# A change to a kernel

A Trainium2 kernel in Tile. Each change is traced through the code before it is run; then its result is given, and at the end why.

## The inputs

From the reference program:

~~~python
D_MODEL = 2048
BATCH = 1
SEQ = 256
DEPTH = 2
A_WIDTH = D_MODEL // 2
A_HEADS = 8
A_HEAD_DIM = A_WIDTH // A_HEADS
GMLP_CHUNK = 128
B_WIDTH = D_MODEL // 2
B_HEAD_DIM = 128
B_HEADS = B_WIDTH // B_HEAD_DIM
HGRN_CHUNK = 64
C_HEAD_DIM = 128
C_HEADS = D_MODEL // C_HEAD_DIM
ATTN_BLOCK = 128
FFN_HIDDEN = ((8 * D_MODEL // 3 + 255) // 256) * 256
CONV_WIDTH = 3
RMS_EPS = 1e-6
N_AB = (DEPTH + 1) // 2
N_C = DEPTH // 2
AB_IN = 2 * A_WIDTH + 4 * B_WIDTH
C_IN = 4 * D_MODEL + C_HEADS
kernel_name = "hybrid_gmlp_hgrn2_fox_convffn"
_drawn_inputs = setup_inputs
def setup_inputs(seed: int = 0) -> dict:
    key = jax.random.key(seed)
    ks = jax.random.split(key, 20)
    f32 = jnp.float32
    def dense(k, shape, fan_in):
        return jax.random.normal(k, shape, f32) * (fan_in ** -0.5)
    def gain(k, shape):
        return 1.0 + 0.02 * jax.random.normal(k, shape, f32)
    def small(k, shape, s=0.02):
        return s * jax.random.normal(k, shape, f32)
    return {
        "x": jax.random.normal(ks[0], (BATCH, SEQ, D_MODEL), f32),
        "mix_norm": gain(ks[1], (DEPTH, D_MODEL)),
        "ab_w_in": dense(ks[2], (N_AB, D_MODEL, AB_IN), D_MODEL),
        "ab_sp_w": dense(ks[3], (N_AB, A_HEADS, GMLP_CHUNK, GMLP_CHUNK), GMLP_CHUNK),
        "ab_sp_b": small(ks[4], (N_AB, A_HEADS, GMLP_CHUNK)),
        "ab_v_norm": gain(ks[5], (N_AB, A_WIDTH)),
        "hgrn_gamma": small(ks[6], (DEPTH + 1, B_WIDTH)),
        "hgrn_o_norm": gain(ks[7], (N_AB, B_HEAD_DIM)),
        "ab_w_out": dense(ks[8], (N_AB, A_WIDTH + B_WIDTH, D_MODEL), A_WIDTH + B_WIDTH),
        "c_w_in": dense(ks[9], (N_C, D_MODEL, C_IN), D_MODEL),
        "c_b_f": small(ks[10], (N_C, C_HEADS), 0.1),
        "c_q_norm": gain(ks[11], (N_C, C_HEAD_DIM)),
        "c_k_norm": gain(ks[12], (N_C, C_HEAD_DIM)),
        "c_w_out": dense(ks[13], (N_C, D_MODEL, D_MODEL), D_MODEL),
        "ffn_norm": gain(ks[14], (DEPTH, D_MODEL)),
        "ffn_w_up": dense(ks[15], (DEPTH, D_MODEL, 2 * FFN_HIDDEN), D_MODEL),
        "ffn_conv_w": dense(ks[16], (DEPTH, CONV_WIDTH, 2 * FFN_HIDDEN), CONV_WIDTH),
        "ffn_conv_b": small(ks[17], (DEPTH, 2 * FFN_HIDDEN)),
        "ffn_w_down": dense(ks[18], (DEPTH, FFN_HIDDEN, D_MODEL), FFN_HIDDEN),
    }
def setup_inputs(seed=0):
    import zlib
    import numpy as np
    out = dict(_drawn_inputs(seed))
    spreads = {}
    factors = {'ab_sp_b': 5.729,
     'ab_v_norm': 7.688,
     'hgrn_gamma': 8.0,
     'hgrn_o_norm': 5.718,
     'c_b_f': 5.06,
     'c_q_norm': 8.0,
     'c_k_norm': 8.0,
     'ffn_norm': 2.862,
     'ffn_conv_b': 3.042}
    for name, (base, spread) in spreads.items():
        noise = np.random.default_rng([zlib.crc32(name.encode()), seed]).standard_normal(out[name].shape)
        drawn = base * np.exp(spread * noise) if base else spread * noise
        out[name] = __import__('jax').numpy.asarray(drawn.astype(out[name].dtype))
    for name, factor in factors.items():
        out[name] = (out[name] * factor).astype(out[name].dtype)
    return out
~~~

## The kernel

This version passes the check below.

~~~python
from contextlib import ExitStack
import concourse.bass as bass
import concourse.tile as tile
from concourse import mybir
from concourse._compat import with_exitstack
F32 = mybir.dt.float32
F32R = mybir.dt.float32r
AF = mybir.ActivationFunctionType
ALU = mybir.AluOpType
AX = mybir.AxisListType
P = 128
S = 256
D = 2048
KT = D // P
NH = 8
CH = 16
HID = 5632
HT = HID // P
GRP = 11
EPS = 1e-6
LEVELS = (64, 32, 16, 8, 4, 2, 1)
NL = len(LEVELS)
MCOLS = (NL + 2) * P
C_MIX, C_FFN, C_GAM = 0, 32, 64
C_ON, C_VN, C_QN, C_KN, C_BF = 88, 89, 97, 98, 99
C_CW = 100
C_CB = C_CW + 2 * 3 * 2 * HT
NPP = C_CB + 2 * 2 * HT
K_ID, K_TRI, K_CM, K_MSK = 0, 128, 256, 384
NK = K_MSK + NL * 64
LNEXP = "natural_log_exp_and_others"
TABLE = {AF.Ln: LNEXP, AF.Exp: LNEXP, AF.Sigmoid: "sigmoid_and_others",
         AF.Gelu: "gelu_and_others", AF.Silu: "silu_and_others"}
@with_exitstack
def tile_trunk(ctx: ExitStack, tc: tile.TileContext, x, pp_d, cst_d, mlev_d,
               w_v, w_f, w_g, w_i, w_q, w_u, w_abo, w_cf, w_cqkv, w_cg, w_co, w_up, w_dn, spw_d, spb_d, out):
    nc = tc.nc
    V, SC, PE = nc.vector, nc.scalar, nc.tensor
    cp = ctx.enter_context(tc.tile_pool(name="cp", bufs=1))
    wp = ctx.enter_context(tc.tile_pool(name="wp", bufs=4))
    apool = ctx.enter_context(tc.tile_pool(name="ap", bufs=KT))
    tp = ctx.enter_context(tc.tile_pool(name="tp", bufs=2))
    pm = ctx.enter_context(tc.tile_pool(name="pm", bufs=3, space=bass.MemoryType.PSUM))
    px = ctx.enter_context(tc.tile_pool(name="px", bufs=1, space=bass.MemoryType.PSUM))
    count = [0]
    def nm(base):
        count[0] += 1
        return f"{base}_{count[0]}"
    xT = []
    xload = []
    for c0, n in ((0, 2), (2, 2), (4, 4), (8, 4), (12, 4)):
        t = cp.tile([P, n, S], F32, tag=f"x{c0}", name=f"x{c0}")
        xload.append((t, c0, n))
        xT += [t[:, i] for i in range(n)]
    pp = cp.tile([P, NPP], F32, tag="pp", name="pp")
    cst = cp.tile([P, NK], F32, tag="cst", name="cst")
    ones = cp.tile([P, P], F32, tag="ones", name="ones")
    eps = cp.tile([P, 1], F32, tag="eps", name="eps")
    one1 = cp.tile([P, 1], F32, tag="one1", name="one1")
    SC.dma_start(pp[:, 0:C_CW], pp_d[:, 0:C_CW])
    for t, c0, n in xload:
        SC.dma_start(t, x[:, c0:c0 + n, :])
    V.memset(ones, 1.0)
    V.memset(eps, EPS)
    V.memset(one1, 1.0)
    ident = cst[:, K_ID:K_ID + P]
    order = mybir.DependencyInfo(mybir.DependencyClass.NoSync, mybir.DependencyReason.DATA)
    epoch = {"set": None, "load": None, "ops": []}
    def act(out_, in_, func, **kw):
        name = TABLE.get(func)
        if name is not None and name != epoch["set"]:
            ld = SC.preload_act_table_set(name)
            for o in epoch["ops"]:
                tc.add_manual_dep(ld.ins, o.ins.name, order, reason="table order")
            epoch.update(set=name, load=ld, ops=[ld])
        r = SC.activation(out_, in_, func, **kw)
        if name is not None:
            tc.add_manual_dep(r.ins, epoch["load"].ins.name, order, reason="table order")
            epoch["ops"].append(r)
        return r
    def bank(tag="px"):
        n = nm(tag)
        return px.tile([P, 512], F32, tag=tag, name=n, bufs=banks[tag])
    banks = {"px": 5}
    flight, queue = [], []
    def tick():
        while queue and len(flight) < depth[0]:
            flight.append(queue.pop(0))
        for g in list(flight):
            if next(g, flight) is flight:
                flight.remove(g)
    depth = [2]
    def drain():
        while flight or queue:
            tick()
    def weights(src, n):
        w = wp.tile([P, n], F32, tag="w", name=nm("w"), bufs=4)
        nc.sync.dma_start(w, src)
        wh = wp.tile([P, n], F32R, tag="wh", name=nm("wh"), bufs=3)
        SC.activation(wh, w, AF.Copy)
        wl = wp.tile([P, n], F32R, tag="wl", name=nm("wl"), bufs=3)
        V.tensor_tensor(wl, w, wh.bitcast(F32), ALU.subtract)
        return wh, wl
    def project(wsrc, acts, chunks=(8, 8), k0=0):
        ps = pm.tile([P, 512], F32, tag="pm", name=nm("pm"))
        nk = sum(chunks)
        done = 0
        for c in chunks:
            lo = (k0 + done) * P
            tick()
            wh, wl = weights(wsrc[:, lo:lo + c * P], c * P)
            for k in range(c):
                a = acts[done + k]
                first, last = done + k == 0, done + k == nk - 1
                PE.matmul(ps, wh[:, k * P:(k + 1) * P], a,
                          start=first, stop=False, skip_group_check=True)
                PE.matmul(ps[:, S:2 * S], wl[:, k * P:(k + 1) * P], a[:, 0:S],
                          start=False, stop=last, skip_group_check=True)
            done += c
        return ps
    def project_tok(wsrc, norm, feed=False):
        ps = [pm.tile([P, 512], F32, tag="pm", name=nm("pm")) for _ in range(2)]
        k = 0
        for c in ((1, 1) + (2,) * 7 if feed else (2,) * 8):
            if feed:
                for i in range(c):
                    norm.feed_split(k + i)
            tick()
            wh, wl = weights(wsrc[:, k * 512:(k + c) * 512], c * 512)
            for T in range(2):
                for i in range(c):
                    a = norm.a[k + i]
                    ah, al = a[:, T * P:(T + 1) * P], a[:, S + T * P:S + (T + 1) * P]
                    h, l = (t[:, i * 512:(i + 1) * 512] for t in (wh, wl))
                    PE.matmul(ps[T], ah, h, start=k + i == 0, stop=False)
                    PE.matmul(ps[T], ah, l, start=False, stop=False)
                    PE.matmul(ps[T], al, h, start=False, stop=k + i == KT - 1)
            if feed:
                for i in range(c):
                    norm.feed_square(k + i)
            k += c
        return ps
    def fold(ps):
        t = tp.tile([P, S], F32, tag="ev", name=nm("ev"), bufs=3)
        SC.activation(t, ps[:, S:2 * S], AF.Copy)
        V.tensor_tensor(t, ps[:, 0:S], t, ALU.add)
        return t
    def project_norm(wsrc, acts, R, out=None):
        t = fold(project(wsrc, acts))
        if out is None:
            out = t
        V.tensor_tensor(out, t, R, ALU.mult)
        return out
    def split(dst, src, gain=None):
        if gain is None:
            SC.activation(dst[:, 0:S], src, AF.Copy)
            V.tensor_tensor(dst[:, S:2 * S], src, dst[:, 0:S].bitcast(F32), ALU.subtract)
        else:
            SC.activation(dst[:, 0:S], src, AF.Copy, scale=gain)
            V.scalar_tensor_tensor(dst[:, S:2 * S], src, gain, dst[:, 0:S].bitcast(F32),
                                   ALU.mult, ALU.subtract)
    def rsq(dst, src, n):
        tag = "sq" if dst.shape[-1] == S else f"rm{len(dst.shape)}{dst.shape[-1]}"
        m = tp.tile(list(dst.shape), F32, tag=tag, name=nm("rm"))
        t = tp.tile(list(dst.shape), F32, tag=tag, name=nm("rt"))
        V.tensor_scalar(m, src, 1.0 / n, EPS, ALU.mult, ALU.add)
        act(dst, m, AF.Ln)
        act(dst, dst, AF.Exp, scale=-0.5)
        V.scalar_tensor_tensor(t, dst, -0.5, dst, ALU.mult, ALU.mult)
        V.tensor_tensor(t, t, m, ALU.mult)
        V.scalar_tensor_tensor(dst, t, 1.5, dst, ALU.add, ALU.mult)
    def sumsq(dst, src, sq):
        V.tensor_tensor(sq, src, src, ALU.mult)
        V.tensor_reduce(dst, sq.rearrange("p (h d) -> p h d", d=P), AX.X, ALU.add)
    class Norm:
        def __init__(self, col):
            self.col = col
            self.a = [None] * KT
            self.acc = cp.tile([P, S], F32, tag="acc", name=nm("acc"), bufs=2)
            self.n = 0
        def feed_split(self, k):
            a = apool.tile([P, 512], F32R, tag="a", name=nm("a"), bufs=KT)
            split(a, xT[k], pp[:, self.col + k:self.col + k + 1])
            self.a[k] = a
        def feed_square(self, k):
            if self.n == 0:
                SC.activation(self.acc, xT[k], AF.Square)
            else:
                sq = tp.tile([P, S], F32, tag="sq", name=nm("sq"))
                SC.activation(sq, xT[k], AF.Square)
                V.tensor_tensor(self.acc, self.acc, sq, ALU.add)
            self.n += 1
        def feed(self, k):
            self.feed_split(k)
            self.feed_square(k)
        def finish(self, tok=False):
            ps = bank()
            PE.matmul(ps[:, 0:S], ones, self.acc, start=True, stop=True)
            R = cp.tile([P, S], F32, tag="R", name=nm("R"), bufs=2)
            rsq(R, ps[:, 0:S], D)
            if not tok:
                return R
            p2 = bank()
            for T in range(2):
                PE.matmul(p2[:, 2 * T:2 * T + 2], self.acc[:, T * P:(T + 1) * P], ones[:, 0:2],
                          start=True, stop=True)
            Rt = cp.tile([P, 2], F32, tag="Rt", name=nm("Rt"), bufs=2)
            rsq(Rt, p2[:, 0:4].rearrange("p (t two) -> p t two", two=2)[:, :, 0], D)
            return R, Rt
    def add_x(m, ps):
        t = tp.tile([P, S], F32, tag="ev", name=nm("ev"), bufs=3)
        SC.activation(t, ps[:, S:2 * S], AF.Copy)
        V.tensor_tensor(xT[m], xT[m], ps[:, 0:S], ALU.add)
        V.tensor_tensor(xT[m], xT[m], t, ALU.add)
    def mixer_ab(norm):
        es = ExitStack()
        hp = es.enter_context(tc.tile_pool(name="hp", bufs=1))
        def quad(n):
            return hp.tile([P, 512], F32R, tag="two", name=nm(n), bufs=2 * NH + 1)
        def keep(n):
            return hp.tile([P, S], F32, tag="keep", name=nm(n), bufs=3 * NH)
        gv = []
        for g in range(2):
            ps = project_tok(w_v[g], norm, feed=g == 0)
            if g == 0:
                R, Rt = norm.finish(tok=True)
            v = hp.tile([P, 2, 512], F32, tag="tok", name=nm("gv"), bufs=2)
            for T in range(2):
                act(v[:, T], ps[T], AF.Gelu, scale=Rt[:, T:T + 1])
            gv.append(v)
        A = norm.a
        SC.dma_start(cst, cst_d)
        wt = hp.tile([P, 2, NH, P], F32, tag="QK", name="wt", bufs=2)
        SC.dma_start(wt[:, 0], spw_d)
        SC.dma_start(wt[:, 1], spb_d.partition_broadcast(P))
        M = hp.tile([P, MCOLS], F32R, tag="M", name="M")
        mst = hp.tile([P, MCOLS], F32, tag="QK", name="mst", bufs=2)
        SC.dma_start(mst, mlev_d)
        SC.dma_start(pp[:, C_CW:NPP], pp_d[:, C_CW:NPP])
        V.tensor_copy(M, mst)
        V.tensor_tensor(wt[:, 0], wt[:, 0], cst[:, K_TRI:K_TRI + P].unsqueeze(1)
                        .to_broadcast([P, NH, P]), ALU.mult)
        ss = hp.tile([P, 4 * NH], F32, tag="ss", name="ss")
        for g in range(2):
            for T in range(2):
                i = (2 * g + T) * 4
                j = hp.tile([P, 512], F32, tag="smk", name=nm("junk"), bufs=1)
                sumsq(ss[:, i:i + 4], gv[g][:, T], j)
        rsq(ss[:, 0:2 * NH], ss[:, 0:2 * NH], P)
        for g in range(2):
            for T in range(2):
                i = (2 * g + T) * 4
                v4 = gv[g][:, T].rearrange("p (h d) -> p h d", d=P)
                V.tensor_tensor(v4, v4, ss[:, i:i + 4].unsqueeze(2).to_broadcast([P, 4, P]), ALU.mult)
        mg = []
        for h in range(NH):
            ps = bank()
            for c in range(2):
                d0 = (h % 4) * P
                PE.matmul(ps[:, c * P:(c + 1) * P], gv[h // 4][:, c, d0:d0 + P], wt[:, 0, h],
                          start=True, stop=True)
            m = keep("mg")
            V.scalar_tensor_tensor(m.rearrange("p (c t) -> p c t", c=2),
                                   ps[:, 0:S].rearrange("p (c t) -> p c t", c=2),
                                   pp[:, C_VN + h:C_VN + h + 1],
                                   wt[:, 1, h].unsqueeze(1).to_broadcast([P, 2, P]),
                                   ALU.mult, ALU.add)
            mg.append(m)
        gam = pp[:, C_GAM:C_GAM + 3 * NH]
        gm = hp.tile([P, 4 * NH], F32, tag="gm", name="gm")
        mx, sm_, lb, omlb = (gm[:, i * NH:(i + 1) * NH] for i in range(4))
        ge = hp.tile([P, 3 * NH], F32, tag="ge", name="ge")
        g3 = [gam[:, i * NH:(i + 1) * NH] for i in range(3)]
        e3 = [ge[:, i * NH:(i + 1) * NH] for i in range(3)]
        V.tensor_tensor(mx, g3[0], g3[1], ALU.max)
        V.tensor_tensor(mx, mx, g3[2], ALU.max)
        for i in range(3):
            V.tensor_tensor(e3[i], g3[i], mx, ALU.subtract)
        act(ge, ge, AF.Exp)
        V.tensor_tensor(omlb, e3[1], e3[2], ALU.add)
        V.tensor_tensor(sm_, omlb, e3[0], ALU.add)
        V.reciprocal(sm_, sm_)
        V.tensor_tensor(omlb, omlb, sm_, ALU.mult)
        V.tensor_tensor(lb, e3[0], sm_, ALU.mult)
        V.tensor_scalar(lb, lb, 2.0 ** -63, None, ALU.max)
        lf, kq, sg = [], [], []
        for h in range(NH):
            z = project_norm(w_f[h], A, R)
            l = keep("lf")
            t = hp.tile([P, 2, S], F32, tag="two", name=nm("kq"), bufs=2 * NH + 1)
            act(l, z, AF.Sigmoid)
            act(t[:, 0], z, AF.Sigmoid, scale=-1.0)
            V.tensor_scalar(t[:, 0], t[:, 0], omlb[:, h:h + 1], None, ALU.mult)
            lf.append(l)
            kq.append(t)
        for h in range(NH):
            act(lf[h], lf[h], AF.Ln, bias=lb[:, h:h + 1], scale=omlb[:, h:h + 1])
        yB = [None] * KT
        def hgrn(h, itok):
            l, t = lf[h], kq[h]
            d0 = (h % 4) * P
            ps = bank()
            for T in range(2):
                PE.transpose(ps[:, T * P:(T + 1) * P], l[:, T * P:(T + 1) * P], ident)
            lh = hp.tile([P, S], F32R, tag="lh", name=nm("lh"), bufs=1)
            ll = hp.tile([P, S], F32R, tag="ll", name=nm("ll"), bufs=1)
            SC.activation(lh, ps[:, 0:S], AF.Copy)
            V.tensor_tensor(ll, ps[:, 0:S], lh.bitcast(F32), ALU.subtract)
            yield
            E = hp.tile([P, 8, S], F32, tag="QK", name=nm("E"), bufs=2)
            st = hp.tile([P, 2, P], F32, tag="st", name=nm("st"), bufs=2)
            for T in range(2):
                tt = slice(T * P, (T + 1) * P)
                for b in range(2):
                    mo = T * P + b * 512
                    dps = bank("pd")
                    PE.matmul(dps, lh[:, tt], M[:, mo:mo + 512], start=True, stop=False)
                    PE.matmul(dps, ll[:, tt], M[:, mo:mo + 512], start=False, stop=True)
                    d3 = dps.rearrange("p (l t) -> p l t", t=P)
                    l0 = T + 4 * b
                    n = min(4, 8 - l0)
                    act(E[:, l0:l0 + n, tt], d3[:, 0:n], AF.Exp)
                    if n < 4:
                        act(E[:, 0, tt], d3[:, 3], AF.Exp)
                if T == 0:
                    dg = bank()
                    for T2 in range(2):
                        t2 = slice(T2 * P, (T2 + 1) * P)
                        PE.matmul(dg[:, t2], t[:, 0, t2], t[:, 1, t2], start=True, stop=True)
                    V.tensor_tensor(st, dg[:, 0:S].rearrange("p (a b) -> p a b", a=2),
                                    ident.unsqueeze(1).to_broadcast([P, 2, P]), ALU.mult)
                    yield
            for li, n in enumerate((P,) + LEVELS):
                ev = E[:, li].rearrange("p (b two n) -> p b two n", two=2, n=n)
                src = t.rearrange("p a s -> p (a s)")
                src = bass.AP(src.tensor, src.offset, [list(src.ap[0]), [2 * n, P // n],
                                                       [S + n, 2], [1, n]])
                V.tensor_tensor(ev, ev, src, ALU.mult)
            yield
            yield
            smk = hp.tile([P, NL * P], F32, tag="smk", name=nm("smk"), bufs=1)
            stv = st.rearrange("p a b -> p (a b)")
            for c0, c1 in ((0, 4), (4, NL)):
                sps = bank()
                for li in range(c0, c1):
                    n = LEVELS[li]
                    for T in range(2):
                        tt = slice(T * P, (T + 1) * P)
                        qv = E[:, 1 + li, tt].rearrange("p (b two n) -> p b two n",
                                                        two=2, n=n)[:, :, 1, :]
                        o0 = (li - c0) * P + T * 64
                        PE.matmul(sps[:, o0:o0 + 64], E[:, 1 + li, tt], qv, start=True, stop=True)
                if c0 == 0:
                    xps = bank()
                    PE.matmul(xps[:, 0:P], E[:, 0, 0:P], E[:, 0, P:S], start=True, stop=True)
                    s128 = hp.tile([P, P], F32, tag="s128", name=nm("s128"), bufs=2)
                    SC.activation(s128, xps[:, 0:P], AF.Copy)
                w = (c1 - c0) * P
                msk = cst[:, K_MSK + c0 * 64:K_MSK + c1 * 64].rearrange("p (l t) -> p l t", t=64)
                V.tensor_tensor(
                    smk[:, c0 * P:c1 * P].rearrange("p (l a t) -> p l a t", a=2, t=64),
                    sps[:, 0:w].rearrange("p (l a t) -> p l a t", a=2, t=64),
                    msk.unsqueeze(2).to_broadcast([P, c1 - c0, 2, 64]), ALU.mult)
                for li in range(c0, c1):
                    n = LEVELS[li]
                    sv = stv.rearrange("p (b two n) -> p b two n", two=2, n=n)[:, :, 1, :]
                    V.tensor_tensor(sv, sv, smk[:, li * P:(li + 1) * P].rearrange(
                        "p (b n) -> p b n", n=n), ALU.add)
            yield
            yield
            op = bank()
            i0, i1 = (itok[:, T, d0:d0 + P] for T in range(2))
            PE.matmul(op[:, 0:P], st[:, 0], i0, start=True, stop=True)
            PE.matmul(op[:, P:S], s128, i0, start=True, stop=False)
            PE.matmul(op[:, P:S], st[:, 1], i1, start=False, stop=True)
            so = hp.tile([P, 2], F32, tag="so", name=nm("so"), bufs=2)
            ot = hp.tile([P, 2, P], F32, tag="ot", name=nm("ot"), bufs=2)
            for T in range(2):
                SC.activation(ot[:, T], op[:, T * P:(T + 1) * P], AF.Square,
                              accum_out=so[:, T:T + 1])
            rsq(so, so, P)
            for T in range(2):
                SC.activation(ot[:, T], op[:, T * P:(T + 1) * P], AF.Copy, scale=so[:, T:T + 1])
            yield
            tps = bank()
            for T in range(2):
                PE.transpose(tps[:, T * P:(T + 1) * P], ot[:, T], ident)
            SC.activation(l, tps[:, 0:S], AF.Copy, scale=pp[:, C_ON:C_ON + 1])
        for h in range(NH):
            if h % 4 == 0:
                ps = project_tok(w_i[h // 4], norm)
                itok = hp.tile([P, 2, 512], F32, tag="tok", name=nm("itok"), bufs=2)
                for T in range(2):
                    SC.activation(itok[:, T], ps[T], AF.Copy, scale=Rt[:, T:T + 1])
            project_norm(w_q[h], A, R, kq[h][:, 1])
            queue.append(hgrn(h, itok))
            sg.append(project_norm(w_g[h], A, R, keep("sg")))
        todo = []
        for h in range(NH):
            z = hp.tile([P, S], F32, tag="zu", name=nm("zu"), bufs=6)
            project_norm(w_u[h], A, R, z)
            todo.append((h, z))
            if h == NH - 1:
                drain()
            if queue or flight:
                continue
            if sg:
                sig = []
                for b in range(NH):
                    s = hp.tile([P, S], F32, tag="zu", name=nm("sig"), bufs=6)
                    act(s, sg[b], AF.Sigmoid)
                    V.tensor_tensor(s, s, sg[b], ALU.mult)
                    V.tensor_tensor(s, s, lf[b], ALU.mult)
                    yB[8 + b] = quad("yb")
                    split(yB[8 + b], s)
                sg = []
            for b, z in todo:
                act(z, z, AF.Gelu)
                V.tensor_tensor(z, z, mg[b], ALU.mult)
                yB[b] = quad("ya")
                split(yB[b], z)
            todo = []
        nxt = Norm(C_FFN)
        ks = [yB[8 + h] for h in range(NH)] + [yB[h] for h in range(NH)]
        for m in range(KT):
            add_x(m, project(w_abo[m], ks))
            nxt.feed(m)
        es.close()
        return nxt
    def mixer_c(norm):
        es = ExitStack()
        hp = es.enter_context(tc.tile_pool(name="cpool", bufs=1))
        dp = es.enter_context(tc.tile_pool(name="dp", bufs=1, space=bass.MemoryType.DRAM))
        A = norm.a
        R, Rt = norm.finish(tok=True)
        yB = []
        os_ = [hp.tile([P, 2, S], F32, tag="two", name=nm("oc"), bufs=CH + 1)
               for _ in range(CH // 2)]
        gq = hp.tile([P, 1], F32, tag="gq", name="gq")
        V.tensor_scalar(gq, pp[:, C_QN:C_QN + 1], float(P) ** -0.5, None, ALU.mult)
        f = project_norm(w_cf, A, R, hp.tile([P, S], F32, tag="f", name="f"))
        fa = hp.tile([P, S], F32, tag="fa", name="fa")
        fc = hp.tile([P, S], F32, tag="fc", name="fc")
        on = hp.tile([P, S], F32, tag="on", name="on")
        V.memset(on, 1.0)
        V.tensor_scalar(f, f, pp[:, C_BF:C_BF + 1], None, ALU.add)
        SC.activation(fa, f, AF.Abs)
        act(fa, fa, AF.Exp, scale=-1.0)
        act(fa, fa, AF.Ln, bias=one1)
        V.scalar_tensor_tensor(f, f, 0.0, fa, ALU.min, ALU.subtract)
        V.tensor_tensor_scan(fc, on, f, 0.0, ALU.mult, ALU.add)
        cd = dp.tile([CH, S], F32, tag="cd", name="cd")
        nc.sync.dma_start(cd, fc[0:CH, :])
        ct = hp.tile([P, 2, CH], F32, tag="ct", name="ct")
        for T in range(2):
            ps = bank()
            PE.transpose(ps[:, 0:P], fc[:, T * P:(T + 1) * P], ident)
            V.tensor_copy(ct[:, T], ps[:, 0:CH])
        cb = hp.tile([P, CH, S], F32, tag="cb", name="cb")
        nc.sync.dma_start(cb, cd.partition_broadcast(P))
        def attend(h, q, k, v):
            d0 = (h % 4) * P
            tps = bank()
            for j, t in enumerate((q, k)):
                for T in range(2):
                    PE.transpose(tps[:, (2 * j + T) * P:(2 * j + T + 1) * P], t[:, T, d0:d0 + P], ident)
            qk = hp.tile([P, 2, S], F32, tag="qk", name=nm("qk"), bufs=2)
            for j, g in enumerate((gq, pp[:, C_KN:C_KN + 1])):
                SC.activation(qk[:, j], tps[:, j * S:(j + 1) * S], AF.Copy, scale=g)
            yield
            sp = bank()
            PE.matmul(sp[:, 0:P], qk[:, 0, 0:P], qk[:, 1, 0:P], start=True, stop=True)
            PE.matmul(sp[:, P:3 * P], qk[:, 0, P:S], qk[:, 1], start=True, stop=True)
            sc = hp.tile([P, 3, P], F32, tag="sc", name=nm("sc"), bufs=3)
            scf = sc.rearrange("p a b -> p (a b)")
            V.scalar_tensor_tensor(scf[:, 0:P], sp[:, 0:P], ct[:, 0, h:h + 1], cb[:, h, 0:P],
                                   ALU.add, ALU.subtract)
            V.scalar_tensor_tensor(scf[:, P:3 * P], sp[:, P:3 * P], ct[:, 1, h:h + 1], cb[:, h],
                                   ALU.add, ALU.subtract)
            V.tensor_tensor(sc[:, 0::2], sc[:, 0::2], cst[:, K_CM:K_CM + P].unsqueeze(1)
                            .to_broadcast([P, 2, P]), ALU.add)
            mxs = hp.tile([P, 2], F32, tag="mxs", name=nm("mxs"), bufs=2)
            sms = hp.tile([P, 2], F32, tag="sms", name=nm("sms"), bufs=2)
            parts = ((0, P), (P, 3 * P))
            for T, (a, b) in enumerate(parts):
                V.tensor_reduce(mxs[:, T:T + 1], scf[:, a:b], AX.X, ALU.max, negate=True)
            for T, (a, b) in enumerate(parts):
                act(scf[:, a:b], scf[:, a:b], AF.Exp, bias=mxs[:, T:T + 1],
                    accum_out=sms[:, T:T + 1])
            V.reciprocal(sms, sms)
            for T, (a, b) in enumerate(parts):
                V.tensor_scalar(scf[:, a:b], scf[:, a:b], sms[:, T:T + 1], None, ALU.mult)
            yield
            yield
            pps = bank()
            for b in range(3):
                PE.transpose(pps[:, b * P:(b + 1) * P], sc[:, b], ident)
            pt = hp.tile([P, 3 * P], F32, tag="pt", name=nm("pt"), bufs=2)
            SC.activation(pt, pps[:, 0:3 * P], AF.Copy)
            yield
            op = bank()
            PE.matmul(op[:, 0:S], v[:, 0, d0:d0 + P], pt[:, 0:S], start=True, stop=False)
            PE.matmul(op[:, P:S], v[:, 1, d0:d0 + P], pt[:, S:3 * P], start=False, stop=True)
            V.tensor_copy(os_[h // 2][:, h % 2], op[:, 0:S])
        for g in range(CH // 4):
            qkv = []
            ss = hp.tile([P, 2, 2, 4], F32, tag="ss", name=nm("ss"), bufs=2)
            for j in range(3):
                ps = project_tok(w_cqkv[j * (CH // 4) + g], norm)
                z = hp.tile([P, 2, 512], F32, tag=f"z{j}", name=nm("z"), bufs=2)
                for T in range(2):
                    SC.activation(z[:, T], ps[T], AF.Copy, scale=Rt[:, T:T + 1])
                    if j < 2:
                        s = hp.tile([P, 512], F32, tag="junk", name=nm("junk"), bufs=1)
                        sumsq(ss[:, j, T], z[:, T], s)
                if j < 2:
                    rsq(ss[:, j], ss[:, j], P)
                    for T in range(2):
                        z4 = z[:, T].rearrange("p (h d) -> p h d", d=P)
                        V.tensor_tensor(z4, z4, ss[:, j, T].unsqueeze(2).to_broadcast([P, 4, P]),
                                        ALU.mult)
                qkv.append(z)
            queue.extend(attend(h, *qkv) for h in range(4 * g, 4 * g + 4))
        todo = []
        for h in range(CH):
            z = hp.tile([P, S], F32, tag="zg", name=nm("zg"), bufs=6)
            project_norm(w_cg[h], A, R, z)
            todo.append((h, z))
            if queue or flight:
                continue
            for b, z in todo:
                act(z, z, AF.Sigmoid)
                V.tensor_tensor(z, z, os_[b // 2][:, b % 2], ALU.mult)
                yB.append(hp.tile([P, 512], F32R, tag="two", name=nm("yc"), bufs=CH + 1))
                split(yB[b], z)
            todo = []
        nxt = Norm(C_FFN + KT)
        for m in range(KT):
            add_x(m, project(w_co[m], yB))
            nxt.feed(m)
        es.close()
        return nxt
    def ffn(l, norm, last):
        es = ExitStack()
        hp = es.enter_context(tc.tile_pool(name="fp", bufs=1))
        A = norm.a
        R = norm.finish()
        nxt = None if last else Norm(C_MIX + KT)
        def conv(j):
            z = project_norm(w_up[l, j], A, R)
            def w(i):
                c = C_CW + (l * 3 + i) * 2 * HT + j
                return pp[:, c:c + 1]
            cb = C_CB + l * 2 * HT + j
            c = hp.tile([P, S], F32, tag="conv", name=nm("conv"), bufs=4)
            SC.activation(c, z, AF.Identity, bias=pp[:, cb:cb + 1], scale=w(2))
            V.scalar_tensor_tensor(c[:, 1:], z[:, :S - 1], w(1), c[:, 1:], ALU.mult, ALU.add)
            V.scalar_tensor_tensor(c[:, 2:], z[:, :S - 2], w(0), c[:, 2:], ALU.mult, ALU.add)
            return c
        def up(g):
            hid = []
            for i in range(GRP):
                j = g * GRP + i
                a = conv(j)
                b = conv(HT + j)
                act(a, a, AF.Silu)
                V.tensor_tensor(a, a, b, ALU.mult)
                t = hp.tile([P, 512], F32R, tag="hid", name=nm("hid"), bufs=2 * GRP)
                split(t, a)
                hid.append(t)
            return hid
        def down(g, hid):
            for m in range(KT):
                add_x(m, project(w_dn[l, m], hid, chunks=(6, 5), k0=g * GRP))
                if g == HT // GRP - 1:
                    if last:
                        nc.sync.dma_start(out[:, m, :], xT[m])
                    else:
                        nxt.feed(m)
        hids = [up(0)]
        for g in range(HT // GRP):
            if g + 1 < HT // GRP:
                hids.append(up(g + 1))
            down(g, hids[g])
        es.close()
        return nxt
    banks.update(px=3, pd=2)
    norm = mixer_ab(Norm(C_MIX))
    norm = ffn(0, norm, False)
    norm = mixer_c(norm)
    ffn(1, norm, True)
def _constants(np):
    r = np.arange(P)
    cst = np.zeros((P, NK), np.float32)
    cst[:, K_ID:K_ID + P] = np.eye(P)
    cst[:, K_TRI:K_TRI + P] = (r[:, None] <= r[None, :])
    cst[:, K_CM:K_CM + P] = np.where(r[None, :] > r[:, None], -1e30, 0.0)
    mlev = np.zeros((P, NL + 2, P), np.float32)
    mlev[:, 0] = r[:, None] > r[None, :]
    mlev[:, NL + 1] = r[:, None] <= r[None, :]
    j = np.arange(64)
    for i, n in enumerate(LEVELS):
        t = (j // n) * 2 * n + n + j % n
        cst[:, K_MSK + i * 64:K_MSK + (i + 1) * 64] = (
            (r[:, None] // (2 * n) == t[None, :] // (2 * n)) & (r[:, None] % (2 * n) < n))
        mid = (r // (2 * n)) * 2 * n + n - 1
        mlev[:, 1 + i] = (((r[:, None] > mid[None, :]) & (r[:, None] <= r[None, :])) |
                          ((r[:, None] > r[None, :]) & (r[:, None] <= mid[None, :])))
    return cst, mlev.reshape(P, MCOLS)
def kernel(**inputs):
    import numpy as np
    import concourse.bacc as _bacc
    import concourse.tile as _tile
    from concourse.bass_utils import run_bass_kernel_spmd as _run
    a = {k: np.asarray(v) for k, v in inputs.items()}
    def cols(v):
        return np.ascontiguousarray(v.reshape(-1, P).T)
    def blocks(w, n=P):
        k, m = w.shape
        return np.ascontiguousarray(
            w.reshape(k // P, P, m // n, n).transpose(2, 1, 0, 3)).reshape(m // n, P, k // P * n)
    bf = np.zeros((P, 1), np.float32)
    bf[:CH, 0] = a["c_b_f"][0]
    pp = np.concatenate([
        cols(a["mix_norm"]), cols(a["ffn_norm"]), cols(a["hgrn_gamma"]), cols(a["hgrn_o_norm"]),
        cols(a["ab_v_norm"]), cols(a["c_q_norm"]), cols(a["c_k_norm"]), bf,
        cols(a["ffn_conv_w"]), cols(a["ffn_conv_b"])], axis=1)
    assert pp.shape == (P, NPP)
    cst, mlev = _constants(np)
    def ab(part):
        c = "uvqfig".index(part) * (D // 2)
        return a["ab_w_in"][0][:, c:c + D // 2]
    wc = a["c_w_in"][0]
    wf = np.concatenate([wc[:, 4 * D:], np.zeros((D, P - CH), np.float32)], axis=1)
    arrays = {
        "x": a["x"][0].reshape(S, KT, P).transpose(2, 1, 0),
        "pp": pp, "cst": cst, "mlev": mlev,
        "w_v": blocks(ab("v"), 512), "w_f": blocks(ab("f")), "w_g": blocks(ab("g")),
        "w_i": blocks(ab("i"), 512), "w_q": blocks(ab("q")), "w_u": blocks(ab("u")),
        "w_abo": blocks(np.concatenate(
            [a["ab_w_out"][0][D // 2:], a["ab_w_out"][0][:D // 2]], axis=0)),
        "w_cf": blocks(wf)[0], "w_cqkv": blocks(wc[:, :3 * D], 512), "w_cg": blocks(wc[:, 3 * D:4 * D]),
        "w_co": blocks(a["c_w_out"][0]),
        "w_up": np.stack([blocks(w) for w in a["ffn_w_up"]]),
        "w_dn": np.stack([blocks(w) for w in a["ffn_w_down"]]),
        "spw": a["ab_sp_w"][0].transpose(2, 0, 1),
        "spb": a["ab_sp_b"][0],
    }
    nc = _bacc.Bacc("TRN2", target_bir_lowering=False, num_devices=1)
    feed, args = {}, []
    for name, v in arrays.items():
        v = np.ascontiguousarray(v)
        feed[f"in_{name}"] = v
        args.append(nc.dram_tensor(f"in_{name}", v.shape, F32, kind="ExternalInput").ap())
    args.append(nc.dram_tensor("out", (P, KT, S), F32, kind="ExternalOutput").ap())
    with _tile.TileContext(nc) as tc:
        tile_trunk(tc, *args)
    r = _run(nc, [feed], core_ids=[0])
    return np.ascontiguousarray(r.results[0]["out"].transpose(2, 1, 0)).reshape(1, S, D)
~~~

## The check

Each version is built for the chip and then run in the instruction-level simulator with its race detector on. The run must end, and the outputs must be finite and agree with the reference within bounds. A version can fail by a data race, a semaphore race, a deadlock, NaN or inf, wrong values, a read of memory that it has not written, or a refusal by the build. The simulator fills memory that was never written with NaN and refuses most reads of bytes that still belong to an earlier tile. Tile gives a tile its slot at its first write; tiles of one tag take their slots in the order in which the code first writes them, while other ready work may be reordered; a deadlock over slots is found when the kernel is built.

## Change 1, to the kernel above

~~~diff
--- before.py
+++ after.py
@@ -18,6 +18,7 @@
 HT = HID // P
 GRP = 11
 EPS = 1e-6
+WARM = 12
 LEVELS = (64, 32, 16, 8, 4, 2, 1)
 NL = len(LEVELS)
 MCOLS = (NL + 2) * P
@@ -55,13 +56,9 @@
     pp = cp.tile([P, NPP], F32, tag="pp", name="pp")
     cst = cp.tile([P, NK], F32, tag="cst", name="cst")
     ones = cp.tile([P, P], F32, tag="ones", name="ones")
-    eps = cp.tile([P, 1], F32, tag="eps", name="eps")
     one1 = cp.tile([P, 1], F32, tag="one1", name="one1")
-    SC.dma_start(pp[:, 0:C_CW], pp_d[:, 0:C_CW])
-    for t, c0, n in xload:
-        SC.dma_start(t, x[:, c0:c0 + n, :])
+    nc.gpsimd.dma_start(pp[:, 0:C_CW], pp_d[:, 0:C_CW])
     V.memset(ones, 1.0)
-    V.memset(eps, EPS)
     V.memset(one1, 1.0)
     ident = cst[:, K_ID:K_ID + P]
     order = mybir.DependencyInfo(mybir.DependencyClass.NoSync, mybir.DependencyReason.DATA)
@@ -90,6 +87,12 @@
             if next(g, flight) is flight:
                 flight.remove(g)
     depth = [2]
+    SC.preload_act_table_set(LNEXP)
+    for i, (t, c0, n) in enumerate(xload):
+        (SC if i else nc.sync).dma_start(t, x[:, c0:c0 + n, :])
+    warm = pm.tile([P, 512], F32, tag="pm", name="warm")
+    for i in range(WARM):
+        PE.matmul(warm[:, 0:P], ones, ones, start=True, stop=True)
     def drain():
         while flight or queue:
             tick()
@@ -137,7 +140,7 @@
                     PE.matmul(ps[T], al, h, start=False, stop=k + i == KT - 1)
             if feed:
                 for i in range(c):
-                    norm.feed_square(k + i)
+                    norm.feed_square(k + i, nc.gpsimd)
             k += c
         return ps
     def fold(ps):
@@ -182,13 +185,13 @@
             a = apool.tile([P, 512], F32R, tag="a", name=nm("a"), bufs=KT)
             split(a, xT[k], pp[:, self.col + k:self.col + k + 1])
             self.a[k] = a
-        def feed_square(self, k):
+        def feed_square(self, k, eng=None):
             if self.n == 0:
                 SC.activation(self.acc, xT[k], AF.Square)
             else:
                 sq = tp.tile([P, S], F32, tag="sq", name=nm("sq"))
                 SC.activation(sq, xT[k], AF.Square)
-                V.tensor_tensor(self.acc, self.acc, sq, ALU.add)
+                (eng or V).tensor_tensor(self.acc, self.acc, sq, ALU.add)
             self.n += 1
         def feed(self, k):
             self.feed_split(k)
@@ -382,10 +385,12 @@
             for T in range(2):
                 SC.activation(ot[:, T], op[:, T * P:(T + 1) * P], AF.Copy, scale=so[:, T:T + 1])
             yield
+            yield
             tps = bank()
             for T in range(2):
                 PE.transpose(tps[:, T * P:(T + 1) * P], ot[:, T], ident)
-            SC.activation(l, tps[:, 0:S], AF.Copy, scale=pp[:, C_ON:C_ON + 1])
+            V.scalar_tensor_tensor(l, tps[:, 0:S], pp[:, C_ON:C_ON + 1], sg[h],
+                                   ALU.mult, ALU.mult)
         for h in range(NH):
             if h % 4 == 0:
                 ps = project_tok(w_i[h // 4], norm)
@@ -395,31 +400,34 @@
             project_norm(w_q[h], A, R, kq[h][:, 1])
             queue.append(hgrn(h, itok))
             sg.append(project_norm(w_g[h], A, R, keep("sg")))
-        todo = []
+        def gated(b):
+            V.tensor_tensor(lf[b], lf[b], sg[b], ALU.mult)
+            yB[8 + b] = quad("yb")
+            split(yB[8 + b], lf[b])
+            yield
+        todo, gates = [], []
         for h in range(NH):
             z = hp.tile([P, S], F32, tag="zu", name=nm("zu"), bufs=6)
             project_norm(w_u[h], A, R, z)
             todo.append((h, z))
             if h == NH - 1:
                 drain()
-            if queue or flight:
+            if not gates and (queue or flight):
                 continue
-            if sg:
-                sig = []
+            if not gates:
                 for b in range(NH):
-                    s = hp.tile([P, S], F32, tag="zu", name=nm("sig"), bufs=6)
-                    act(s, sg[b], AF.Sigmoid)
-                    V.tensor_tensor(s, s, sg[b], ALU.mult)
-                    V.tensor_tensor(s, s, lf[b], ALU.mult)
-                    yB[8 + b] = quad("yb")
-                    split(yB[8 + b], s)
-                sg = []
+                    act(sg[b], sg[b], AF.Sigmoid)
+                gates = [gated(b) for b in range(NH)]
+                queue.extend(gates)
+                depth[0] = 1
             for b, z in todo:
                 act(z, z, AF.Gelu)
                 V.tensor_tensor(z, z, mg[b], ALU.mult)
                 yB[b] = quad("ya")
                 split(yB[b], z)
             todo = []
+        drain()
+        depth[0] = 2
         nxt = Norm(C_FFN)
         ks = [yB[8 + h] for h in range(NH)] + [yB[h] for h in range(NH)]
         for m in range(KT):
~~~

### Trace

1. The diff in order.
   - `WARM = 12` is a new constant.
   - The `eps` tile, its memset and the SC loads are removed, and `pp[:, 0:C_CW]` now loads from `nc.gpsimd`.
   - After `depth`, the diff adds a bare `SC.preload_act_table_set(LNEXP)`, the `x` loads (first on sync, the rest on SC), and 12 matmuls into a `warm` tile of PSUM tag `pm`.
   - `feed_square` gains `eng`, and `project_tok` passes `nc.gpsimd`, which touches `acc` and tag `sq`.
   - `hgrn` gains one `yield`, and its final write of `l` becomes a `scalar_tensor_tensor` that reads `sg[h]`.
   - The tail of `mixer_ab` gets a generator `gated`, in-place sigmoids on `sg`, `depth[0] = 1`, and a second `drain()`. Tags touched are `zu`, `two` and `keep`.

2. Does any line still name the removed `eps` tile? `rsq` uses the number `EPS`, and the only bias tiles are `one1`, `lb` and `mxs`. No reader remains.

3. Are `pp` and `xT` written before use? `pp` columns 0 to 99 come from one fp32 DMA without a cast. Columns 100 onward still come from `SC.dma_start(pp[:, C_CW:NPP], ...)`. All five `xload` tiles are loaded before `Norm(C_MIX)` feeds anything. Each is an ordinary tile write, so Tile's tracking makes the readers wait whichever queue issues it.

4. The warm-up: `PE.matmul(warm[:, 0:P], ones, ones, start=True, stop=True)`. `V.memset(ones, 1.0)` precedes it, both operands are fp32 SBUF [128,128], and the output is 512 bytes per partition in one bank. Nothing reads `warm`. Could it hold its slot? `pm` has 3 slots: `warm` takes one, the first `project_tok` takes two, and the next tile takes `warm`'s slot after its last matmul. That matmul depends only on the memset. The new occupant starts with `start=True`, which per the Trainium skill's PSUM page clears the bank's written-bits. PSUM totals 3 + 3 + 2 = 8 banks, as before.

5. The bare table load has no manual order edge. Could it land after a different set's load? It has no data inputs, is the first ScalarE compute instruction traced, and is ready at once. The Gelu load carries edges to the Ln and Exp operations of `norm.finish`, which need all 16 squares. Overtaking would require a ready, earliest instruction to be held past that whole chain. Before that point `act` loads `LNEXP` again, and landing beside that is harmless. The printed code gives no reason for such a delay, so a small residue remains.

6. `(eng or V).tensor_tensor(self.acc, self.acc, sq, ALU.add)` on GpSimd: is it legal? `acc` and `sq` are both SBUF fp32 [128,256]. The Trainium skill's GPSIMD page forbids PSUM, and none is touched. The same page warns that consecutive Pool instructions do not order the cores when partitions cross cores; here each partition updates itself, and Tile tracks the dependency as well. Tag `sq` has 2 slots: each `sq` is written by ScalarE, read once and freed. `rsq`'s `m` and `t` come after all 15 adds. The final `PE.matmul(..., self.acc, ...)` is a tracked read.

7. Legality of `V.scalar_tensor_tensor(l, tps[:, 0:S], pp[...], sg[h], ...)`: one PSUM input, one SBUF input, SBUF output, all [128,256] from partition 0. Bank `tps` is allocated and consumed after the new yield, so no bank is held across it.

8. Does `sg[h]` exist when the generator reads it? `hgrn(h)` is queued before `sg.append(project_norm(w_g[h], ...))`, so ticks must be counted. The yields are 1, 1, 2, 2, then 2, so a generator finishes on its 9th `next`. Count tick 1 as the first after `hgrn(0)` is queued: each `project` gives 2 ticks, each `project_tok` 8.
   - `hgrn(0)` runs ticks 1–9, and `sg[0]` is appended after tick 2.
   - `hgrn(1)` is queued after 4 and runs 5–13; `hgrn(2)` runs 10–18; `hgrn(3)` runs 14–22.
   - The second `project_tok` covers 15–22; `hgrn(4)` is queued after 24 and runs 25–33; `hgrn(5)` runs 29–37.
   - `hgrn(6)` runs 34–42; `hgrn(7)` runs 38–46, and `sg[7]` is appended after tick 38.
   In each case the index exists well before the 9th step.

9. Does the extra yield upset single-slot tags? `lh` and `ll` (1 slot) live from step 1 to step 3. `hgrn(1)` starts at 5 against `hgrn(0)` step 3 at 3; `hgrn(2)` at 10 against 7; `hgrn(6)` at 34 against 31; `hgrn(7)` at 38 against 36. None overlap. `smk` is used within step 5. `ot` spans steps 7 to 9 with 2 slots, and at most two generators are in flight.

10. Tag `zu` has 6 slots, and deferred `z` tiles hold them. The `w_u` projections use ticks 39–40 for h=0, 41–42 for h=1, and 45–46 for h=3. At h=3, `hgrn(7)` finishes at tick 46, so `todo` holds 4 tiles when `if not gates and (queue or flight)` falls through. Four of six fits, and the former `sig` tiles are gone. Later trips hold one `z` each.

11. Gate values: `l` becomes output × `C_ON` × g. Then `act(sg[b], sg[b], AF.Sigmoid)` makes sigmoid(g), and `gated` multiplies. The product is output × g × sigmoid(g), as before. All raw `sg` reads precede the in-place sigmoids in program order. The sigmoids precede the Gelu switch, and `gated` uses only Copy and VectorE, so no table epoch is interleaved.

12. Does every gate run before `ks` reads `yB`? With depth 1 each gate takes two ticks. Trips h=4 to 6 give 6 ticks, h=7 gives 2, and its `drain()` runs the rest. The second `drain()` repeats that on empty lists. When depth falls to 1, flight is empty.

13. Tag `two` has 17 slots: 8 `kq`, then 16 of `ya`/`yb` in mixed order. The first nine use free slots, and the rest take `kq` slots whose last reader was step 3 of finished generators. Each tile is written as soon as it is created, and 16 live tiles fit. `keep` stays at 8 + 8 + 8 = 24 of 24.

14. Weighing: the riskiest new access is the read of `sg[h]` in a generator queued before that entry exists. It closes with `sg.append(project_norm(w_g[h], A, R, keep("sg")))`, two ticks into a nine-step generator. The `zu` count closes at 4 of 6. The unordered table load is only a weak possibility. The forecast is that the version passes.

Verdict before the run: it passes the check (chance of passing: 90 in 100).

### Result

The version passed the check.

## Why change 1 passed

A near version deadlocked:

~~~text
DeadlockException: Deadlock detected!
Tile sig_594_3073 (needed by I-3075, InstActivation from kernel.py::73) is waiting for a slot of tag 'keep' of pool 'hp' (bufs=24); all of that tag's slots are held by lf_128_670, lf_138_725, lf_148_779, lf_158_833, lf_168_887, lf_178_941, lf_188_995, lf_198_1049, mg_105_570, mg_107_575, mg_109_580, mg_111_585, mg_113_590, mg_115_595, mg_117_600, mg_119_605, sg_235_1261, sg_262_1398, sg_299_1583, sg_337_1772, sg_414_2166, sg_441_2303, sg_478_2488, sg_516_2677.
[cut]
~~~

From that version to this one:

~~~diff
--- before.py
+++ after.py
@@ -390,5 +390,6 @@
             for T in range(2):
                 PE.transpose(tps[:, T * P:(T + 1) * P], ot[:, T], ident)
-            SC.activation(l, tps[:, 0:S], AF.Copy, scale=pp[:, C_ON:C_ON + 1])
+            V.scalar_tensor_tensor(l, tps[:, 0:S], pp[:, C_ON:C_ON + 1], sg[h],
+                                   ALU.mult, ALU.mult)
         for h in range(NH):
             if h % 4 == 0:
@@ -400,11 +401,10 @@
             queue.append(hgrn(h, itok))
             sg.append(project_norm(w_g[h], A, R, keep("sg")))
-        def gated(b, s, z):
-            V.tensor_tensor(s, s, z, ALU.mult)
-            V.tensor_tensor(s, s, lf[b], ALU.mult)
+        def gated(b):
+            V.tensor_tensor(lf[b], lf[b], sg[b], ALU.mult)
             yB[8 + b] = quad("yb")
-            split(yB[8 + b], s)
-            yield
-        todo = []
+            split(yB[8 + b], lf[b])
+            yield
+        todo, gates = [], []
         for h in range(NH):
             z = hp.tile([P, S], F32, tag="zu", name=nm("zu"), bufs=6)
@@ -413,14 +413,12 @@
             if h == NH - 1:
                 drain()
-            if sg and (queue or flight):
+            if not gates and (queue or flight):
                 continue
-            if sg:
-                sigs = []
+            if not gates:
                 for b in range(NH):
-                    s = keep("sig")
-                    act(s, sg[b], AF.Sigmoid)
-                    sigs.append(s)
-                queue.extend(gated(b, sigs[b], sg[b]) for b in range(NH))
-                sg = []
+                    act(sg[b], sg[b], AF.Sigmoid)
+                gates = [gated(b) for b in range(NH)]
+                queue.extend(gates)
+                depth[0] = 1
             for b, z in todo:
                 act(z, z, AF.Gelu)
@@ -430,4 +428,5 @@
             todo = []
         drain()
+        depth[0] = 2
         nxt = Norm(C_FFN)
         ks = [yB[8 + h] for h in range(NH)] + [yB[h] for h in range(NH)]
~~~

The likeliest place to break was tag `keep`, sized `bufs=3 * NH` = 24 and already filled by `mg`, `lf` and `sg`, 8 each. This version creates no further tile there: `act(sg[b], sg[b], AF.Sigmoid)` writes in place, and `gated` multiplies into `lf[b]`.

The near version wrote `s = keep("sig")`. Its message shows `sig_594_3073` waiting while exactly 8 `lf`, 8 `mg` and 8 `sg` tiles hold all 24 slots. By the code no holder could go first. Each `sg[b]` and `lf[b]` was still to be read by `gated`, which needs `s`. Each `mg[b]` is read only after the Gelu, whose table load `act` orders behind the earlier sigmoids. So the first `sig` waited on releases that waited on it.

The in-place write keeps the mathematics. `l` first takes the raw `sg[h]` in `hgrn`. The sigmoid overwrites `sg` only after the last generator has ended at tick 46, and `gated` then multiplies by it. The deciding rule, that a tile needs a free slot of its tag at its first write, is stated with the check and borne out by the message.

The trace in hindsight. Step 13 decided it: "`keep` stays at 8 + 8 + 8 = 24 of 24" is the count the near version exceeded, and step 11 follows the in-place values. The ticks recount as written: nine-step generators, `hgrn(7)` on 38–46, four `zu` tiles deferred.

Step 2 is false in "the only bias tiles are `one1`, `lb` and `mxs`". `conv` also passes `bias=pp[:, cb:cb + 1]`. No reader of `eps` remains, so nothing follows from it.

Step 5 rests on a guess about the scheduler, since the bare `preload_act_table_set` has no order edge. A chip was not run. Step 14 ranks `sg[h]` and `zu` and leaves the full `keep` tag out.

To carry over. When a change gives values in a full tag a second form, count that tag's live tiles at the new first write and check whether every holder's last reader must come after it. Overwriting in place is sound only once every raw reader comes earlier in the code.
